# A change to a kernel

A Trainium2 kernel in raw Bass. Each change is traced through the code before it is run; then its result is given, and at the end why.

## The inputs

From the reference program:

~~~python
D_MODEL = 1024
BATCH = 1
SEQ = 2048
DEPTH = 1
GRID_W = 64
CTX_LEN = 256
N_BRANCH = 4
BR_W = D_MODEL // 4
HEAD_DIM = 64
N_HEADS = BR_W // HEAD_DIM
CHUNK = 128
NA_ROWS = 8
NA_COLS = 16
LORA_W = 64
LORA_A = 64
RW_IN = 3 * BR_W + LORA_W + LORA_A
POOL_WINDOWS = (2, 4, 8, 16)
EPS = 1e-6
GN_EPS = 64e-5
IN_COLS = 10 * BR_W + RW_IN + N_BRANCH * D_MODEL
SEGMENTS = (("gm_u", BR_W), ("gm_v", BR_W), ("gm_g", BR_W),
            ("na_q", BR_W), ("na_k", BR_W), ("na_v", BR_W), ("na_g", BR_W),
            ("rw_in", RW_IN), ("rw_g", BR_W),
            ("pl_p", BR_W), ("pl_g", BR_W),
            ("merge", N_BRANCH * D_MODEL))
kernel_name = "hybrid_gmlp_natten_rwkv7_pool_dit"
_drawn_inputs = setup_inputs
def setup_inputs(seed: int = 0) -> dict:
    key = jax.random.key(seed)
    ks = jax.random.split(key, 32)
    f32 = jnp.float32
    def nrm(k, shape, s):
        return jax.random.normal(k, shape, f32) * s
    L, D, H, N = DEPTH, D_MODEL, N_HEADS, HEAD_DIM
    return {
        "x": nrm(ks[0], (BATCH, SEQ, D), 1.0),
        "c": nrm(ks[1], (BATCH, D), 1.0),
        "ctx": nrm(ks[2], (BATCH, CTX_LEN, D), 1.0),
        "c_ctx": nrm(ks[3], (D,), 1.0),
        "ada_w": nrm(ks[4], (L, D, 3 * D), 0.5 * D ** -0.5),
        "ada_b": nrm(ks[5], (L, 3 * D), 0.02),
        "norm_g": 1.0 + nrm(ks[6], (L, D), 0.05),
        "w_in": nrm(ks[7], (L, D, IN_COLS), D ** -0.5),
        "gm_ln_g": 1.0 + nrm(ks[8], (L, H, N), 0.05),
        "gm_ln_b": nrm(ks[9], (L, H, N), 0.02),
        "gm_ws": nrm(ks[10], (L, H, CHUNK, CHUNK), CHUNK ** -0.5),
        "gm_bs": 1.0 + nrm(ks[11], (L, H, CHUNK), 0.05),
        "na_rpb": nrm(ks[12], (L, H, 2 * NA_ROWS - 1, 2 * NA_COLS - 1), 0.1),
        "rw_mu": jax.random.uniform(ks[13], (L, RW_IN), f32, 0.0, 1.0),
        "rw_w0": jax.random.uniform(ks[14], (L, 2, BR_W), f32, -6.0, -1.0),
        "rw_w2": nrm(ks[15], (L, 2, LORA_W, BR_W), 0.1),
        "rw_a0": nrm(ks[16], (L, 2, BR_W), 0.1),
        "rw_a2": nrm(ks[17], (L, 2, LORA_A, BR_W), 0.1),
        "rw_kk": 0.85 + nrm(ks[18], (L, BR_W), 0.05),
        "rw_ka": 1.0 + nrm(ks[19], (L, BR_W), 0.05),
        "rw_rk": nrm(ks[20], (L, H, N), 0.1),
        "rw_gn_g": 1.0 + nrm(ks[21], (L, BR_W), 0.05),
        "rw_gn_b": nrm(ks[22], (L, BR_W), 0.02),
        "pl_w": nrm(ks[23], (L, H, N, N), N ** -0.5),
        "pl_scale": 1.0 + nrm(ks[24], (L, BR_W), 0.1),
        "w_br": nrm(ks[25], (L, N_BRANCH, BR_W, D), BR_W ** -0.5),
        "w_out": nrm(ks[26], (L, D, D), D ** -0.5),
        "final_g": 1.0 + nrm(ks[27], (D,), 0.05),
    }
def setup_inputs(seed=0):
    import zlib
    import numpy as np
    out = dict(_drawn_inputs(seed))
    spreads = {}
    factors = {'ctx': 3.475,
     'c_ctx': 2.74,
     'ada_b': 3.502,
     'norm_g': 3.258,
     'gm_ln_g': 22.473,
     'gm_ln_b': 50.59,
     'gm_bs': 21.47,
     'na_rpb': 200.0,
     'rw_w2': 6.31,
     'rw_a0': 8.0,
     'rw_kk': 199.707,
     'rw_ka': 4.63,
     'rw_gn_g': 51.897,
     'rw_gn_b': 200.0,
     'pl_scale': 16.559}
    for name, (base, spread) in spreads.items():
        noise = np.random.default_rng([zlib.crc32(name.encode()), seed]).standard_normal(out[name].shape)
        drawn = base * np.exp(spread * noise) if base else spread * noise
        out[name] = __import__('jax').numpy.asarray(drawn.astype(out[name].dtype))
    for name, factor in factors.items():
        out[name] = (out[name] * factor).astype(out[name].dtype)
    return out
~~~

## The kernel

This version passes the check below. Parts that the changes do not touch are left out, as marked.

~~~python
import numpy as np
import concourse.bass as bass
from concourse import mybir
from contextlib import ExitStack
F32 = mybir.dt.float32
F32R = mybir.dt.float32r
ALU = mybir.AluOpType
ACT = mybir.ActivationFunctionType
AX = mybir.AxisListType
P = 128
D = 1024
KT = D // P
CTX = 256
SEQ = 2048
NT = CTX + SEQ
BLK = 512
NB = SEQ // BLK
BR = 256
CH = 64
# ... lines 20 to 22 left out
Z_CTX, Z_LAT = 1, CTX + 2
GRID = 64
NDR = 15
T_GU, T_GV, T_GG, T_Q, T_K, T_V, T_NG, T_RW, T_RG, T_PP, T_PG, T_END = 0, 2, 4, 6, 8, 10, 12, 14, 21, 23, 25, 27
# ... lines 27 to 31 left out
        self.sem = ctx.enter_context(nc.semaphore(name))
# ... lines 33 to 41 left out
def front_stage(nc, t, s):
# ... lines 43 to 51 left out
    with ExitStack() as ctx:
        sb = lambda name, shape, dt=F32: ctx.enter_context(nc.sbuf_tensor(name, shape, dt))
        sem = lambda name: ctx.enter_context(nc.semaphore(name))
        with ExitStack() as early:
            ada = early.enter_context(nc.sbuf_tensor("ada", [P, KT, 2 * D], F32))
            x0 = early.enter_context(nc.sbuf_tensor("x_rows_first", [P, 8, D], F32))
        hh, hl = sb("h_hi", [P, 7, 4, BLK], F32R), sb("h_lo", [P, 7, 4, BLK], F32R)
        wh, wl = sb("w_hi", [P, 7, 4, P], F32R), sb("w_lo", [P, 7, 4, P], F32R)
        raw = sb("w_raw", [P, 4, 4, P])
        zs = sb("z_slots", [P, 4, BLK])
        with ExitStack() as early:
            st = early.enter_context(nc.sbuf_tensor("h_stage", [P, KT, HALF], F32))
# ... lines 64 to 70 left out
        late, t2 = xr[:, 2, :], xr[:, 2:4, :].rearrange("p a (b t) -> p (a b) t", t=BLK)
        rows = zs[:, 1, :]
        ps = ctx.enter_context(nc.psum_tensor("proj_ps", [P, 8, BLK], F32))
# ... lines 74 to 86 left out
        w_sum, w_hi, w_lo, p_done = sem("w_sums"), sem("w_hi_ready"), sem("w_lo_ready"), sem("products_done")
# ... lines 88 to 92 left out
        V, A, T, G = nc.vector, nc.scalar, nc.tensor, nc.gpsimd
# ... lines 94 to 221 left out
        def _(act):
# ... lines 223 to 241 left out
            def modulate_first(j):
                for k in range(4, 8):
                    cols = st[:, k, j * BLK:(j + 1) * BLK]
# ... lines 245 to 263 left out
            def gates(turn):
                for q, n in ((Z11, 3), (Z22, 5), (Z21, 6), (Z12, 7)):
                    act.wait_ge(ev, turn * 7 + n)
                    A.activation(zs[:, q, :], zs[:, q, :], ACT.Sigmoid).then_inc(gated, 1)
# ... lines 268 to 370 left out
        def _(dve):
# ... lines 372 to 381 left out
            def modulate_first(j):
                for k in range(4):
                    cols = st[:, k, j * BLK:(j + 1) * BLK]
# ... lines 385 to 706 left out
        self.sem = ctx.enter_context(nc.semaphore(name))
# ... lines 708 to 715 left out
    def after(self, eng, turn, result):
        eng.wait_ge(self.sem, turn * self.each + self.at[result])
# ... lines 718 to 727 left out
def recurrence_local_stage(nc, t, s, chain):
    with ExitStack() as ctx:
        sb = lambda name, shape, dt=F32: ctx.enter_context(nc.sbuf_tensor(name, shape, dt))
        sem = lambda name: ctx.enter_context(nc.semaphore(name))
# ... lines 732 to 745 left out
        X, Z, G = (sb(n, [P, 2, 2, 2, CH]) for n in ("inv", "inv_t", "inv_g"))
# ... lines 747 to 759 left out
        ps = ctx.enter_context(nc.psum_tensor("rw_ps", [P, 8, BLK], F32))
# ... lines 761 to 787 left out
        def units(eng, prologue, unit):
# ... lines 789 to 886 left out
        V, A, T = nc.vector, nc.scalar, nc.tensor
# ... lines 888 to 1045 left out
        def _(act):
            act.wait_ge(consts_set.sem, 8)
            def scaled(n):
# ... lines 1049 to 1143 left out
        def _(pe):
# ... lines 1145 to 1196 left out
            def unit(n, d, nxt):
                done = lambda ins, name: main_p.done(ins, f"{name}{d}")
                def before(results, name):
# ... lines 1200 to 1328 left out
                for g in range(2):
                    for m in range(2):
                        at = g * 256 + m * CH
                        for part in range(3):
                            for q in range(2):
                                for c in range(2):
                                    ch = slice(m * P + q * CH, m * P + (q + 1) * CH)
                                    bh = Bt[half(c), g, ch]
                                    o_p, o_q = (ps[half(q), c, at + i * P:at + i * P + CH] for i in range(2))
# ... lines 1338 to 1348 left out
LATE = 4 * NC_ALL * CH
L_G, L_K, L_Q, L_V = 0, 0, NT, NT + SEQ
L_OUT = L_V + NT
L_BONUS, L_RG, L_BIAS, L_PROBS = L_OUT + BLK, L_OUT + 2 * BLK, L_OUT + 3 * BLK, L_OUT
L_W, L_ROWS = ((0, 2 * D), (0, 4 * D), (0, 6 * D), (1, 4 * D)), 2 * D
L_X, L_FG, L_BHI = 6 * D, 8 * D, 8 * D
def late_part(a, first, width):
    return a[:, :, first:first + width]
def recurrence_stage(nc, t, s):
    with ExitStack() as ctx:
        with ExitStack() as under:
            s["late"] = under.enter_context(nc.sbuf_tensor("late_rows", [P, 2, LATE], F32))
        chain = {"P": ctx.enter_context(nc.sbuf_tensor("chunk_p", [P, 2, NC_ALL, 2, CH], F32)),
                 "Q": ctx.enter_context(nc.sbuf_tensor("chunk_q", [P, 2, NC_ALL, 2, CH], F32)),
                 "tot": ctx.enter_context(nc.sbuf_tensor("chunk_decay", [P, 2, NC_ALL, 2], F32)),
                 "centre": ctx.enter_context(nc.sbuf_tensor("head_centre", [P, P], F32))}
        recurrence_local_stage(nc, t, s, chain)
        recurrence_chain_stage(nc, t, s, chain)
def recurrence_chain_stage(nc, t, s, chain):
    with ExitStack() as ctx:
        sb = lambda name, shape, dt=F32: ctx.enter_context(nc.sbuf_tensor(name, shape, dt))
        sem = lambda name: ctx.enter_context(nc.semaphore(name))
# ... lines 1371 to 1375 left out
        gt, rg = sb("g_in", [P, 2, 2, 2, BLK]), sb("rw_gate", [P, 2, 2, BLK])
        gin = sb("gm_in", [P, 2, 6, BLK])
        sq, rows, dev, gout = sb("norm_sq", [P, 2, BLK]), sb("norm_rows", [P, NCK, BR]), sb("norm_dev", [P, 3, 2, BLK]), sb("gm_out", [P, 2, 2, BLK])
        sums, nx, ny, nt = sb("norm_sums", [P, NK]), sb("norm_var", [P, 2, NK]), sb("norm_root", [P, 2, NK]), sb("norm_step", [P, 2, NK])
        gn = sb("gn_params", [P, 2, 2])
        wt = sb("gm_w_t", [P, 4, P])
        lnp, bs, bf = sb("gm_ln", [P, 2, 2]), sb("gm_bias", [P, 2, P]), sb("gm_bias_all", [P, 2, P])
        ada, ada_bias = sb("ada_gate", [P, 2, D]), sb("ada_gate_bias", [P, KT])
        gsc, grow = sb("silu_c_padded", [P, KT, 32]), sb("gate_row_parts", [P, 2 * P])
        ps = ctx.enter_context(nc.psum_tensor("chain_ps", [P, 8, BLK], F32))
        p_done, s_done = sem("state_products"), sem("states_done")
# ... lines 1387 to 1394 stand in the diff
        gm_n = Results(ctx, nc, "gm_vector_norm", ["sum0", "sum1", "x", "seed", "rows0", "rows1"])
# ... lines 1396 to 1399 left out
        rw_in_a = Results(ctx, nc, "rw_scalar_in", ["gate", "bonus0", "bonus1"])
# ... lines 1401 to 1409 left out
        o_p = Results(ctx, nc, "rw_products", ["o0", "o1"])
# ... lines 1411 to 1413 left out
        V, A, T, G = nc.vector, nc.scalar, nc.tensor, nc.gpsimd
        half = lambda h: slice(h * CH, (h + 1) * CH)
        z = lambda a, c: t["zT"][a:a + 2, :, c].rearrange("m p t -> p m t")
# ... lines 1417 to 1424 stand in the diff
        of_block = lambda b: dev[:, (b + 2) % 3]
# ... lines 1426 to 1433 left out
        def _(sp):
            cols = lambda b: slice(Z_LAT + b * BLK, Z_LAT + (b + 1) * BLK)
            def load_v(b):
                if b >= 2:
                    gm_p.after(sp, b - 2, "rows1")
                sp.dma_start(gin[:, b % 2, 2:4, :], z(T_GV, cols(b))).then_inc(v_in[b % 2], 16)
            def load_ug(b):
                if b >= 2:
                    gm_g.after(sp, b - 2, "ug")
                sp.dma_start(gin[:, b % 2, 0:2, :], z(T_GU, cols(b))).then_inc(ug_in[b % 2], 16)
                sp.dma_start(gin[:, b % 2, 4:6, :], z(T_GG, cols(b))).then_inc(ug_in[b % 2], 16)
            def load_g(b):
                lat = slice(CTX + b * BLK, CTX + (b + 1) * BLK)
                for d in range(2):
                    sp.dma_start(g_of(b)[:, d], t["gT"][d, :, :, lat].rearrange("m p t -> p m t")).then_inc(g_in[b % 2], 16)
            def load_y(b):
                lat = slice(CTX + b * BLK, CTX + (b + 1) * BLK)
                if b < 2:
                    gm_p.after(sp, b + 2, "rows1")
                    gm_g.after(sp, b + 2, "ug")
                else:
                    rw_o.after(sp, b - 2, "o1")
# ... lines 1456 to 1464 stand in the diff
                src = t["ada_w"].rearrange("l (k p) n -> p (l k) n", p=P)[:, 2 * n:2 * n + 2, 2 * D:3 * D]
                sp.dma_start(ada[:], src).then_inc(ada_in, 16)
            def load_na(m, first, name):
                rows = late_part(s["late"], first, NT)
                sp.dma_start(rows[:, :, 0:CTX], z(m, slice(Z_CTX, Z_CTX + CTX))).then_inc(s["na_in"][name], 16)
                sp.dma_start(rows[:, :, CTX:NT], z(m, slice(Z_LAT, Z_LAT + SEQ))).then_inc(s["na_in"][name], 16)
            def store(m, b, n):
                sp.dma_start(t["branchT"][m:m + 2, :, b * BLK:(b + 1) * BLK].rearrange("m p t -> p m t"), gout[:, n % 2]).then_inc(out_stored[n % 2], 16)
            sp.dma_start(wraw, t["gm_ws"].rearrange("l g p q -> p (l g) q")).then_inc(w_in, 16)
# ... lines 1474 to 1479 stand in the diff
            load_v(2)
# ... lines 1481 to 1494 left out
            load_y(0)
            load_gates(0)
            sp.wait_ge(s_done, 4 * 21 + 4)
            load_gates(3)
            gm_v.after(sp, 2, "m1")
            store(0, 2, 2)
# ... lines 1501 to 1514 stand in the diff
            for b in (1, 2):
# ... lines 1516 to 1519 left out
            sp.wait_ge(out_stored[1], 16 * 3)
            sp.wait_ge(out_stored[0], 16 * 4)
        @block.gpsimd
        def _(pool):
# ... lines 1524 to 1540 left out
            def mask_bias():
                masks, bias = s["na_masks"], late_part(s["late"], L_BIAS, NDR * GRID)
                pool.wait_ge(s["na_bias_in"], 16 * 4)
                for h in range(2):
                    w = bias[half(h), :, :].rearrange("p m (r c) -> p m r c", c=GRID)
                    for m in range(2):
                        masks.step(pool, G.affine_select(out=w[:, m, :, 0:GRID - 16], in_=w[:, m, :, 0:GRID - 16], compare_op=ALU.is_ge,
                                                         fill=-1e30, base=8, pattern=[[0, NDR], [1, GRID - 16]], channel_multiplier=-1))
                        masks.step(pool, G.affine_select(out=w[:, m, :, 16:GRID], in_=w[:, m, :, 16:GRID], compare_op=ALU.is_gt,
                                                         fill=-1e30, base=8 - 16, pattern=[[0, NDR], [-1, GRID - 16]], channel_multiplier=1))
            for b in range(NB):
# ... lines 1552 to 1564 stand in the diff
        def _(pe):
            def chain_step(i, d):
# ... lines 1567 to 1602 left out
            def gate(n, i):
# ... lines 1604 to 1632 left out
            def outputs(b, p):
                pe.wait_ge(g_in[b % 2], 32 * (b // 2) + 32)
                if b >= 2:
                    rw_o.after(pe, b - 2, f"o{p}")
                elif b == 0:
                    gm_n.after(pe, NB - 1, f"rows{p}")
                for c in range(8):
                    for d in range(2):
                        for h in range(2):
                            ch = CC + b * 8 + c
                            i = ch if d == 0 else NC_ALL - 1 - ch + CC
                            last = T.matmul(ps[half(h), 6 * (b % 2) + p, c * CH:(c + 1) * CH], state(d, p, i)[half(h), :],
                                            g_of(b)[half(h), d, p, c * CH:(c + 1) * CH], start=(d == 0), stop=(d == 1))
                o_p.done(last, f"o{p}")
            def statistics(b):
                if b:
                    rw_x.after(pe, b - 1, "x")
                for p in range(2):
                    rw_a.after(pe, b, f"sq{p}")
                    for c in range(NCK):
                        at = b * NK + 4 * c + 2 * p
                        last = T.matmul(ps[:, 5, at:at + 2], sq[:, p, c * P:(c + 1) * P], s["heads"][:, 0:P:CH], start=True, stop=True)
                last.then_inc(st_p, 1)
# ... lines 1656 to 1666 left out
            outputs(0, 1)
# ... lines 1668 to 1670 left out
            statistics(0)
            outputs(1, 0)
            outputs(1, 1)
            outputs(2, 0)
            statistics(1)
# ... lines 1676 to 1688 stand in the diff
            root_columns(3)
        @block.scalar
        def _(act):
            def gelu(b, name, of, arrived, n):
                act.wait_ge(arrived, n)
                gm_in_a.done(A.activation(gin[:, b % 2, of:of + 2, :], gin[:, b % 2, of:of + 2, :], ACT.Gelu_apprx_tanh), name)
# ... lines 1695 to 1707 stand in the diff
                for r in range(2):
                    gm_p.after(act, b, f"rows{r}")
# ... lines 1710 to 1713 left out
                    A.copy(wt[:], ps[:, 5, :].rearrange("p (g t) -> p g t", g=4)).then_inc(wt_set, 1)
                if b + 1 < NB:
# ... lines 1716 to 1731 stand in the diff
                    else:
                        gm_n.after(act, NB - 1, f"sum{p}")
                    rw_a.done(A.activation(sq[:, p, :], of_block(b)[:, p, :], ACT.Square), f"sq{p}")
# ... lines 1735 to 1744 left out
            act.wait_ge(gn_in, 32)
            gates(0)
            squares(0)
            gates(1)
# ... lines 1749 to 1759 stand in the diff
            q = late_part(s["late"], L_Q, SEQ)
            for cols in (slice(0, BLK), slice(BLK, SEQ)):
                A.activation(q[:, :, cols], q[:, :, cols], ACT.Copy, scale=CH ** -0.5).then_inc(s["na_q_scaled"], 1)
        @block.vector
        def _(dve):
# ... lines 1765 to 1785 left out
            def scaled(b, p):
# ... lines 1787 to 1793 left out
            def gated(b, p):
                gm_v.after(dve, b, f"s{p}")
                if p == 0:
                    gm_g.after(dve, b, "ug")
                    if b >= 2:
                        dve.wait_ge(out_stored[b % 2], 16)
# ... lines 1800 to 1805 left out
            V.tensor_copy(gsc[:, :, 0], s["mod"][:, 1, 2 * KT:3 * KT]).then_inc(gsc_set, 1)
# ... lines 1807 to 1809 left out
            def set_bias():
                dve.wait_ge(bias_in, 16 * 6)
                dve.wait_ge(wsum_ps, 1)
                for p in range(2):
                    V.scalar_tensor_tensor(bf[:, p, :], ps[:, 5, p * P:(p + 1) * P], lnp[:, 1, p:p + 1], bs[:, p, :], ALU.mult, ALU.add).then_inc(bias_set, 1)
            for b in range(NB):
                for j in range(2 * EACH):
                    chain_step(1 + AHEAD + b * EACH + j // 2, j % 2)
                    late = 0 if b else 4
# ... lines 1819 to 1832 left out
            def summed(b, p):
                if p == 0:
# ... lines 1835 to 1838 left out
                    dve.wait_ge(y_in[b % 2], 16 * (b // 2 + 1))
                o_p.after(dve, b, f"o{p}")
                rw_o.done(V.tensor_tensor(of_block(b)[:, p, :], ps[:, 6 * (b % 2) + p, :], gin[:, b % 2, p, :], ALU.add), f"o{p}")
            def statistics(b):
                if b >= 2:
                    dve.wait_ge(root_a, b - 1)
                dve.wait_ge(st_p, b + 1)
                if b == 2:
                    dve.wait_ge(ada_b_in, 16)
                    dve.wait_ge(gate_ps, NB + 1)
                    by_block = ps[:, 5, 2 * P:4 * P].rearrange("p (m j q) -> p j m q", m=2, q=32)
                    V.tensor_tensor(s["mod"][:, 0, 2 * KT:3 * KT].rearrange("p (j m) -> p j m", m=2), by_block[:, :, :, 0],
                                    ada_bias[:].rearrange("p (j m) -> p j m", m=2), ALU.add)
                seed(lambda ins, name: rw_x.own(dve, b, ins, name), ps[:, 5, b * NK:(b + 1) * NK], GN_EPS, b)
# ... lines 1853 to 1858 left out
            def finished(b):
# ... lines 1860 to 1870 left out
                dve.wait_ge(out_stored[b % 2], 16 * (2 + b // 2))
                rw_v.done(V.tensor_tensor(out_of(b), of_block(b), gate_of(b), ALU.mult), "out")
            def gated_bonus(b):
                rw_in_a.after(dve, GATES.index(b), "bonus1")
                V.tensor_tensor(bonus_of(b), bonus_of(b), gate_of(b), ALU.mult).then_inc(rw_c, 1)
            def gated_values(b):
                rw_in_a.after(dve, GATES.index(b), "bonus1")
                for p in range(2):
                    rw_a.after(dve, b, f"sq{p}")
                    x = of_block(b)[:, p, :]
                    V.scalar_tensor_tensor(x, x, gn[:, 0, p:p + 1], gate_of(b)[:, p, :], ALU.mult, ALU.mult).then_inc(rw_m, 1)
            def rooted(b, values, bonus):
# ... lines 1883 to 1888 left out
                if b < NB - 1:
                    dve.wait_ge(out_stored[b % 2], 16 * (2 + b // 2))
# ... lines 1891 to 1894 left out
            dve.wait_ge(gn_in, 32)
# ... lines 1896 to 1899 left out
            for p in range(2):
                scaled(NB - 1, p)
            for p in range(2):
                gated(NB - 1, p)
            statistics(0)
            summed(1, 0)
            summed(1, 1)
            gated_bonus(3)
            summed(2, 0)
# ... lines 1909 to 1920 stand in the diff
            gated_values(3)
            rooted(3, 1, 0)
def attention_stage(nc, t, s):
    ROWS, KR, BAND = SEQ // GRID, 8, 8 * GRID
    PADW = 2 * GRID - 1
    KEYS = BAND + CTX
    with ExitStack() as ctx:
        sb = lambda name, shape, dt=F32: ctx.enter_context(nc.sbuf_tensor(name, shape, dt))
        sem = lambda name: ctx.enter_context(nc.semaphore(name))
# ... lines 1930 to 1936 left out
        on = s["heads"]
        st = sb("softmax_stats", [P, 4, 2, 3])
        rsum = sb("softmax_rsum", [P, 2])
        EDGE = 8
        pp, s2, s4, s8 = (s["wo_rows"][:, n * (SEQ + 2 * EDGE):(n + 1) * (SEQ + 2 * EDGE)] for n in range(4))
        dd, pg = sb("pool_diff", [P, 2, SEQ]), v[:, :, 0:SEQ]
        edge = sb("pool_edge", [P, 2, 2, EDGE])
        plw, pls = v[:, :, SEQ:SEQ + P], sb("pool_scale", [P, 2])
        ps = ctx.enter_context(nc.psum_tensor("na_ps", [P, 8, BLK], F32))
        pool_in, pg_in, plw_in, plw_set, diff_set = (sem(n) for n in ("pool_in", "pool_gate_in", "pool_w_in", "pool_w_set", "pool_diff_set"))
        pl_ps, pl_out, pl_silu, pl_stored = sem("pool_products"), sem("pool_out_ready"), sem("pool_silu"), s["pl_stored"]
# ... lines 1948 to 1953 left out
        fv = row("front_vector", ["b0", "n0", "b1", "n1"])
        bvc, bvr, bvg = row("turned_context", ["PC"]), row("outputs_scaled", ["r", "o"]), row("outputs_gated", ["g"])
# ... lines 1956 to 1962 stand in the diff
        side = lambda p, h: h if p == 0 else 1 - h
        EDGES = [r for r in range(ROWS) if r < 4 or r > ROWS - 4]
        def place(r):
            start = min(max(r - 4, 0), ROWS - KR)
# ... lines 1967 to 1969 left out
        valid = lambda r: 0 <= r < ROWS
# ... lines 1971 to 1973 left out
        def turned_values(n):
# ... lines 1975 to 1980 stand in the diff
            lat = slice(Z_LAT, Z_LAT + SEQ)
            z = lambda a, c: t["zT"][a:a + 2, :, c].rearrange("m p t -> p m t")
            for p in range(2):
                for h in range(2):
                    sp.dma_start(ng[half(p), side(p, h), :], t["zT"][T_NG + p, half(h), lat]).then_inc(loads["g"], 16)
            sp.dma_start(pp[:, EDGE:EDGE + SEQ], t["zT"][T_PP, :, lat]).then_inc(pool_in, 16)
            sp.dma_start(t["gateRow"].rearrange("(k p) -> p k", p=P), s["mod"][:, 0, 2 * KT:3 * KT]).then_inc(gate_out, 16)
            sp.wait_ge(v_turned, 17)
            sp.dma_start(pg, z(T_PG, lat)).then_inc(pg_in, 16)
            sp.wait_ge(plw_set, 1)
            for g in range(4):
                sp.dma_start(plw[half(g % 2), g // 2, half(g % 2)], t["pl_w"][0, g, :, :]).then_inc(plw_in, 16)
            sp.dma_start(pls[:], t["pl_scale"].rearrange("l (m p) -> p (l m)", p=P)).then_inc(plw_in, 16)
            sp.wait_ge(diff_set, 1)
            sp.dma_start(pp[:, EDGE:EDGE + SEQ], t["zT"][T_PP + 1, :, lat]).then_inc(pool_in, 16)
            for first, end in PARTS:
                if first == PARTS[1][0]:
                    sp.wait_ge(gate_out, 16)
                    fp.after(sp, D // GRID - 1, "S")
                    sp.dma_start(q[:, 0, 0:D], t["gateRow"].rearrange("(a d) -> a d", a=1).to_broadcast([P, D])).then_inc(gate_in, 16)
                    sp.wait_ge(diff_set, 2)
                    for m in range(KT):
                        sp.dma_start(s["wo_rows"][:, m * D:(m + 1) * D], t["w_out"][0, m * P:(m + 1) * P, :]).then_inc(s["wo_in"], 16)
                if end == ROWS:
                    fp.after(sp, ROWS - 1, "S")
                    sp.wait_ge(scaled, KT)
# ... lines 2007 to 2018 left out
            for b in range(NB):
                sp.wait_ge(pl_out, b + 1)
                c = slice(b * BLK, (b + 1) * BLK)
                sp.dma_start(t["branchT"][6:8, :, c].rearrange("m p t -> p m t"), pg[:, :, c]).then_inc(pl_stored, 16)
        @block.gpsimd
        def _(pool):
            nc.gpsimd.memset(wins[:, :, :, BAND:KEYS], 0.0).then_inc(wins_zero, 1)
            def set_window(r):
                win = place(r)[2]
                nc.gpsimd.tensor_copy(wins[:, window(r), :, 0:BAND], bias[:, :, win:win + BAND]).then_inc(win_set, 1)
# ... lines 2029 to 2035 left out
            nc.gpsimd.memset(plw, 0.0).then_inc(plw_set, 1)
# ... lines 2037 to 2046 left out
            G = nc.gpsimd
            W = SEQ + 2 * EDGE
            mid = slice(EDGE, EDGE + SEQ)
            for p in range(2):
                pool.wait_ge(pool_in, 16 * (p + 1))
                step(G.tensor_tensor(s2[:, 1:W], pp[:, 0:W - 1], pp[:, 1:W], ALU.add))
                step(G.tensor_tensor(s4[:, 2:W - 1], s2[:, 1:W - 2], s2[:, 3:W], ALU.add))
                if p:
                    step(G.tensor_tensor(s8[:, 4:W - 3], s4[:, 2:W - 5], s4[:, 6:W - 1], ALU.add))
                    step(G.tensor_tensor(s2[half(1), 8:W - 7], s8[half(1), 4:W - 11], s8[half(1), 12:W - 3], ALU.add))
                for h, src in enumerate((s8, s2) if p else (s2, s4)):
                    c, w = half(h), 2 << (2 * p + h)
                    for sd, cols in ((0, slice(EDGE, 2 * EDGE)), (1, slice(SEQ, SEQ + EDGE))):
                        step(G.tensor_tensor(src[c, cols], src[c, cols], edge[c, p, sd, :], ALU.mult))
                    step(G.tensor_scalar(src[c, mid], src[c, mid], 1.0 / w, None, ALU.mult))
# ... lines 2062 to 2070 stand in the diff
                fv.after(act, r, f"n{p}")
                if p == 0 and r >= 2:
# ... lines 2073 to 2103 left out
            for b in range(NB):
                c = slice(b * BLK, (b + 1) * BLK)
                A.activation(pg[:, :, c], pg[:, :, c], ACT.Silu).then_inc(pl_silu, 1)
        @block.vector
        def _(dve):
            def front(r, p):
# ... lines 2110 to 2113 left out
                fv.own(dve, r, V.tensor_tensor_reduce(out=sall[:, p, :], in0=ps[:, 2 * p:2 * p + 2, :].rearrange("p b k -> p (b k)")[:, 0:KEYS],
                                                      in1=wins[:, window(r), p, :], scale=1.0, scalar=-3e38, op0=ALU.add, op1=ALU.max,
                                                      accum_out=x[:, 0:1]), f"b{p}")
                fv.done(V.tensor_scalar(x[:, 1:2], x[:, 0:1], -1.0, None, ALU.mult), f"n{p}")
# ... lines 2118 to 2123 stand in the diff
            v_copy(1)
            front(0, 1)
            for n in range(3, V_TURNS, 2):
                v_copy(n)
            for n in STEPS:
                if valid(n - 3):
                    r = n - 3
                    if r == 0:
                        dve.wait_ge(silu_done, 1)
# ... lines 2133 to 2138 stand in the diff
                    front(n, 0)
                    front(n, 1)
                if valid(n - 2):
# ... lines 2142 to 2145 left out
                    by_pair = rsum[:, :].rearrange("p (m o) -> p m o", o=1).to_broadcast([P, 2, CH])
                    bvr.done(V.tensor_tensor(on[:].rearrange("p (m c) -> p m c", m=2), ps[:, 7, 0:P].rearrange("p (m c) -> p m c", m=2),
                                             by_pair, ALU.mult), "o")
# ... lines 2149 to 2168 stand in the diff
                start = place(r)[0]
                pe.wait_ge(q_scaled, 1 if (r + 1) * GRID <= BLK else 2)
                if r >= 1:
                    fv.after(pe, r - 1, "b1")
# ... lines 2173 to 2215 left out
            def pool_products(b):
                if b == 0:
# ... lines 2218 to 2227 stand in the diff
            turn_values()
            for n in STEPS:
# ... lines 2230 to 2235 left out
                if n >= ROWS and n < ROWS + 2:
# ... lines 2237 to 2242 left out
def merge_and_output_stage(nc, t, s):
    NP, NTT = 4, SEQ // P
    with ExitStack() as ctx:
        sb = lambda name, shape, dt=F32: ctx.enter_context(nc.sbuf_tensor(name, shape, dt))
        sem = lambda name: ctx.enter_context(nc.semaphore(name))
# ... lines 2248 to 2252 left out
        gate, br, w = s["merge_gate"], s["merge_rows"], s["merge_w"]
        b_lo, w_lo = merge_rows_of(s["late_lo"]), [merge_w_of(s["late_lo"], i) for i in range(4)]
        y, y_hi, y_lo = split("y", [P, KT, BLK])
        b_hi, w_hi = (s["late_lo"][:, 1, L_BHI:L_BHI + D].rearrange("p (k t) -> p k t", k=2), sb("mb_hi", [P, 2, BLK], F32R)[:]), sb("mw_hi", [P, 4, 2, D], F32R)
# ... lines 2257 to 2260 left out
        ps = ctx.enter_context(nc.psum_tensor("late_ps", [P, 4, 2, BLK], F32))
        w_in, w_h, w_l = s["w_in"], sem("w_hi_ready"), sem("w_lo_ready")
        b_in, b_h, b_l = s["rows_in"], sem("b_hi_ready"), sem("b_lo_ready")
        wo_h, wo_l = sem("wo_hi_ready"), sem("wo_lo_ready")
        gate_in = s["gate_in"]
        units, gated, added = sem("merge_products"), sem("gated"), sem("y_added")
# ... lines 2267 to 2274 left out
        V, A, T = nc.vector, nc.scalar, nc.tensor
# ... lines 2276 to 2281 left out
        def _(sp):
# ... lines 2283 to 2291 left out
            for n in range(NB):
                for i in range(4):
                    for p in range(NP):
                        if p == 3 and (n, i) < (NB - 1, 2):
                            sp.wait_ge(units, 16 * n + 4 * i + 4)
# ... lines 2297 to 2375 left out
        def _(dve):
# ... lines 2377 to 2379 left out
            def split_b(n, i):
                dve.wait_ge(b_h, 4 * n + i + 1)
                V.tensor_tensor(b_lo[:, i % 2, :, :], br[:, i % 2, :, :], plain(b_hi[i % 2]), ALU.subtract).then_inc(b_l, 1)
# ... lines 2383 to 2388 left out
            def multiply(n, i, p):
                dve.wait_ge(gate_in[p][i % 2], 32 * n + 16 * (i // 2) + 16)
                dve.wait_ge(units, 16 * n + 4 * i + p + 1)
                to = gate(p) if i else pair(y, p)
                V.tensor_tensor(to, gate(p), ps[:, p, :, :], ALU.mult).then_inc(gated, 1)
            def add(n, i, p):
# ... lines 2395 to 2397 left out
                V.tensor_tensor(pair(y, p), pair(y, p), gate(p), ALU.add).then_inc(added, 1)
# ... lines 2399 to 2441 left out
            for b in range(2):
                cols = slice(b * BLK, (b + 1) * BLK)
# ... lines 2444 to 2447 left out
                end_v.step(dve, V.tensor_tensor(xr[:, 1, cols], xr[:, 1, cols], ps[:, 3, b, :], ALU.add))
            dve.wait_ge(end_a.sem, 4)
            end_v.step(dve, V.reciprocal(rs[:, 1:2], rt[:, 1:2]))
            end_v.step(dve, V.scalar_tensor_tensor(xr[:, 1, :], xr[:, 1, :], rs[:, 1:2], fg, ALU.mult, ALU.mult))
# ... lines 2452 to 2457 stand in the diff
                    pe.wait_ge(b_l, 4 * n + i + 1)
# ... lines 2459 to 2462 left out
                for c in range(2):
                    cols = slice((2 * p + c) * P, (2 * p + c + 1) * P)
# ... lines 2465 to 2469 left out
                last.then_inc(units, 1)
# ... lines 2471 to 2486 left out
            def tile(n, q):
                rows = slice(q * P, (q + 1) * P)
                pe.wait_ge(gated, 16 * n + 13 + q)
                if (n, q) == (NB - 1, 3):
                    for b in range(2):
                        for k in range(KT):
                            o, cols = ps[:, q, b, :], slice(b * BLK, (b + 1) * BLK)
# ... lines 2494 to 2498 left out
                else:
                    for k in range(KT):
                        if q == 0 and k % 2 == 0:
                            pe.wait_ge(y_l, 4 * n + k // 2 + 1)
                        for b in range(2):
                            o, cols = ps[:, q, b, :], slice(b * BLK, (b + 1) * BLK)
# ... lines 2505 to 2519 left out
def late_stages(nc, t, s):
    EDGE = 8
    with ExitStack() as ctx:
        sem = lambda name: ctx.enter_context(nc.semaphore(name))
        s["late_lo"] = ctx.enter_context(nc.sbuf_tensor("late_lo", [P, 2, LATE], F32R))
        with ExitStack() as under:
            s["wo_rows"] = under.enter_context(nc.sbuf_tensor("wo_rows", [P, 4 * (SEQ + 2 * EDGE)], F32))
        s["wo_lo"] = ctx.enter_context(nc.sbuf_tensor("wo_lo", [P, KT, D], F32R))
        ctx.enter_context(nc.sbuf_tensor("wo_rows_end", [P, 8 * EDGE], F32))
        s["merge_gate"] = lambda p: s["late"][:, p // 2, p % 2 * D:(p % 2 + 1) * D].rearrange("p (c t) -> p c t", c=2)
        s["merge_rows"], s["merge_w"] = merge_rows_of(s["late"]), [merge_w_of(s["late"], i) for i in range(4)]
        s["wo_in"] = sem("wo_in")
        s["gate_in"] = [[sem(f"gate_in{p}{par}") for par in range(2)] for p in range(4)]
# ... lines 2533 to 2540 left out
    half, first = L_W[i]
# ... lines 2542 to 2561 left out
        sem = lambda name: ctx.enter_context(nc.semaphore(name))
# ... lines 2563 to 2586 left out
~~~

## The check

Each version is built for the chip and then run in the instruction-level simulator with its race detector on. The run must end, and the outputs must be finite and agree with the reference within bounds. A version can fail by a data race, a semaphore race, a deadlock, NaN or inf, wrong values, a read of memory that it has not written, or a refusal by the build. The simulator fills memory that was never written with NaN and refuses most reads of bytes that still belong to an earlier tile. The race detector takes semaphore waits and drains, with what follows from them, as order. Queue order serves between TensorE's matmuls and transposes, except in the row-tile case below; on another engine it does not order a compute instruction's write after an earlier compute instruction's read, whatever the distance. It also counts as data races, when nothing orders them, two engines on one PSUM bank and 32-partition quadrant, reads included; two matmuls from different row tiles of one tiling mode into one bank and quadrant; and two Pool instructions in which different Q7 cores both read or both write the same 16 partitions, the cores being counted from each operand's start partition. A wait on an engine's compute instruction covers its earlier compute instructions. Most reads of SBUF or PSUM bytes last written under another tensor's name are refused, padding included.

## Change 1, to the kernel above

~~~diff
--- before.py
+++ after.py
@@ -1387,8 +1387,8 @@
         ada_in, ada_b_in, gate_ps, gate_row, gsc_set = (sem(n) for n in ("ada_gate_in", "ada_gate_bias_in", "gate_products", "gate_row_set", "silu_c_set"))
         w_in, bias_in, gn_in = sem("gm_w_in"), sem("gm_bias_in"), sem("gn_in")
         wt_ps, wt_set, wsum_ps, bias_set = (sem(n) for n in ("gm_w_turned", "gm_w_set", "gm_w_sums", "gm_bias_set"))
-        v_in, ug_in, g_in, y_in, b_in, out_stored = ([sem(f"{n}{i}") for i in range(2)] for n in ("gm_v_in", "gm_ug_in", "g_in", "rw_y_in", "rw_bonus_in", "out_stored"))
-        b3_in = sem("rw_last_bonus_in")
+        v_in, ug_in, g_in, y_in, out_stored = ([sem(f"{n}{i}") for i in range(2)] for n in ("gm_v_in", "gm_ug_in", "g_in", "rw_y_in", "out_stored"))
+        b_in = [sem(f"rw_gates_in{b}") for b in range(NB)]
         newton = [f"n{i}{x}" for i in range(3) for x in "abcd"]
         gm_in_a = Results(ctx, nc, "gm_scalar_in", ["v", "u"])
         gm_a = Results(ctx, nc, "gm_scalar", ["sq0", "sq1", "g"])
@@ -1417,8 +1417,8 @@
         by_head = lambda a: a.rearrange("p (k j) -> p k j", j=CH)
         spread = lambda a: a.rearrange("p (k o) -> p k o", o=1).to_broadcast([P, a.shape[1], CH])
         flat = lambda a: a.rearrange("p a b -> p (a b)")
-        bonus_of = lambda b: late_part(s["late"], L_BONUS, BLK) if b == NB - 1 else gin[:, b % 2, 4:6, :]
-        gate_of = lambda b: late_part(s["late"], L_RG, BLK) if b == NB - 1 else rg[:, b % 2]
+        bonus_of = lambda b: late_part(s["late"], L_BONUS, BLK) if b == NB - 1 else gt[:, 0, 0] if b == 2 else gin[:, b, 4:6, :]
+        gate_of = lambda b: late_part(s["late"], L_RG, BLK) if b == NB - 1 else gt[:, 0, 1] if b == 2 else rg[:, b]
         g_of = lambda b: (late_part(s["late"], L_G + (b - 2) * 2 * BLK, 2 * BLK).rearrange("p d (m t) -> p d m t", m=2) if b >= 2
                           else gt[:, b])
         out_of = lambda b: late_part(s["late"], L_OUT, BLK) if b == NB - 1 else gout[:, b % 2]
@@ -1456,9 +1456,8 @@
                 sp.dma_start(gin[:, b % 2, 0:2, :], t["yT"][0, :, :, lat].rearrange("m p t -> p m t")).then_inc(y_in[b % 2], 16)
             def load_gates(b):
                 lat = slice(CTX + b * BLK, CTX + (b + 1) * BLK)
-                arrived = b3_in if b == NB - 1 else b_in[b % 2]
-                sp.dma_start(bonus_of(b), t["bonusT"][:, :, lat].rearrange("m p t -> p m t")).then_inc(arrived, 16)
-                sp.dma_start(gate_of(b), z(T_RG, cols(b))).then_inc(arrived, 16)
+                sp.dma_start(bonus_of(b), t["bonusT"][:, :, lat].rearrange("m p t -> p m t")).then_inc(b_in[b], 16)
+                sp.dma_start(gate_of(b), z(T_RG, cols(b))).then_inc(b_in[b], 16)
             def load_ada(n):
                 if n:
                     sp.wait_ge(gate_ps, n)
@@ -1474,6 +1473,13 @@
             load_v(0)
             load_ug(0)
             load_ada(0)
+            for n, name in enumerate(("gm_ln_g", "gm_ln_b")):
+                sp.dma_start(lnp[:, n, :], t[name].rearrange("l (m h) n -> (h n) (l m)", h=2)).then_inc(bias_in, 16)
+            for g in range(4):
+                sp.dma_start(bs[half(g % 2), g // 2, :], t["gm_bs"][0, g:g + 1, :].to_broadcast([CH, P])).then_inc(bias_in, 16)
+            sp.dma_start(ada_bias[:], t["ada_b"].rearrange("l (m p) -> p (l m)", p=P)[:, 2 * KT:3 * KT]).then_inc(ada_b_in, 16)
+            sp.dma_start(gn[:, 0, :], t["rw_gn_g"].rearrange("l (m p) -> p (l m)", p=P)).then_inc(gn_in, 16)
+            sp.dma_start(gn[:, 1, :], t["rw_gn_b"].rearrange("l (m p) -> p (l m)", p=P)).then_inc(gn_in, 16)
             load_v(1)
             load_ug(1)
             load_g(0)
@@ -1501,14 +1507,15 @@
             load_y(1)
             load_gates(1)
             sp.wait_ge(s_done, 4 * (STEPS + 1))
+            o_p.after(sp, 0, "o1")
+            load_gates(2)
+            load_y(2)
             sp.dma_start(late_part(s["late"], L_Q, SEQ), z(T_Q, slice(Z_LAT, Z_LAT + SEQ))).then_inc(s["na_in"]["q"], 16)
-            load_y(2)
             gm_v.after(sp, 3, "m1")
             store(0, 3, 3)
+            load_y(3)
             load_na(T_V, L_V, "v")
-            load_y(3)
             rw_v.after(sp, 0, "out")
-            load_gates(2)
             store(4, 0, NB)
             o_p.after(sp, 3, "o1")
             load_na(T_K, L_K, "k")
@@ -1552,13 +1559,12 @@
                 if b == NB - 2:
                     pool.wait_ge(s_done, 4 * 21 + 4)
                     load_na_bias()
-                if b == NB - 1:
-                    mask_bias()
                 roots(gm_g, b, lambda: gm_n.after(pool, b, "seed"), (nx[:, b % 2], ny[:, b % 2]))
                 gm_a.after(pool, b, "g")
                 gm_in_a.after(pool, b, "u")
                 gm_v.earlier(pool, b, "m1")
                 gm_g.done(G.tensor_tensor(dev[:, 1], gin[:, b % 2, 0:2, :], gin[:, b % 2, 4:6, :], ALU.mult), "ug")
+            mask_bias()
             for b in range(NB - 1):
                 roots(rw_g, b, lambda: rw_x.after(pool, b, "seed"), (nx[:, b % 2], ny[:, b % 2]))
         @block.tensor
@@ -1676,13 +1682,13 @@
             root_columns(0)
             outputs(2, 1)
             outputs(3, 0)
-            outputs(3, 1)
             pe.wait_ge(gate_row, 1)
             rw_x.after(pe, 1, "x")
             for m in range(2):
                 last = T.transpose(ps[:, 5, 2 * P + m * P:2 * P + (m + 1) * P], grow[:, m * P:(m + 1) * P], s["ident"][:])
             last.then_inc(gate_ps, 1)
             statistics(2)
+            outputs(3, 1)
             root_columns(1)
             statistics(3)
             root_columns(2)
@@ -1695,13 +1701,6 @@
             def gelus(b):
                 gelu(b, "v", 2, v_in[b % 2], 16 * (b // 2 + 1))
                 gelu(b, "u", 0, ug_in[b % 2], 32 * (b // 2 + 1))
-            for n, name in enumerate(("gm_ln_g", "gm_ln_b")):
-                act.dma_start(lnp[:, n, :], t[name].rearrange("l (m h) n -> (h n) (l m)", h=2)).then_inc(bias_in, 16)
-            for g in range(4):
-                act.dma_start(bs[half(g % 2), g // 2, :], t["gm_bs"][0, g:g + 1, :].to_broadcast([CH, P])).then_inc(bias_in, 16)
-            act.dma_start(ada_bias[:], t["ada_b"].rearrange("l (m p) -> p (l m)", p=P)[:, 2 * KT:3 * KT]).then_inc(ada_b_in, 16)
-            act.dma_start(gn[:, 0, :], t["rw_gn_g"].rearrange("l (m p) -> p (l m)", p=P)).then_inc(gn_in, 16)
-            act.dma_start(gn[:, 1, :], t["rw_gn_b"].rearrange("l (m p) -> p (l m)", p=P)).then_inc(gn_in, 16)
             gelu(0, "v", 2, v_in[0], 16)
             gelu(0, "u", 0, ug_in[0], 32)
             for b in range(NB):
@@ -1716,16 +1715,13 @@
                     gelus(b + 1)
                 gm_a.done(A.activation(gin[:, b % 2, 4:6, :], gin[:, b % 2, 4:6, :], ACT.Silu), "g")
             def gates(b):
-                if b == NB - 1:
-                    act.wait_ge(b3_in, 32)
-                else:
-                    act.wait_ge(b_in[b % 2], 32 * (b // 2 + 1))
+                act.wait_ge(b_in[b], 32)
                 rw_in_a.done(A.activation(gate_of(b), gate_of(b), ACT.Silu), "gate")
                 for p in range(2):
                     bonus = bonus_of(b)[:, p, :]
                     rw_in_a.done(A.activation(bonus, bonus, ACT.Identity, bias=gn[:, 1, p:p + 1]), f"bonus{p}")
-            def squares(b, pairs=(0, 1)):
-                for p in pairs:
+            def squares(b):
+                for p in range(2):
                     rw_o.after(act, b, f"o{p}")
                     if b:
                         act.wait_ge(st_p, b)
@@ -1749,11 +1745,10 @@
             gates(3)
             squares(1)
             spread_roots(0)
+            gates(2)
             squares(2)
             spread_roots(1)
-            squares(3, (0,))
-            gates(2)
-            squares(3, (1,))
+            squares(3)
             spread_roots(2)
             spread_roots(3)
             act.wait_ge(s["na_in"]["q"], 16)
@@ -1909,12 +1904,12 @@
             statistics(1)
             finished(0)
             summed(2, 1)
+            gated_bonus(2)
             summed(3, 0)
+            statistics(2)
             summed(3, 1)
-            statistics(2)
+            gated_values(2)
             finished(1)
-            gated_values(2)
-            gated_bonus(2)
             statistics(3)
             last_roots()
             rooted(2, 0, 1)
@@ -1956,7 +1951,6 @@
         bs = row("back_scalar", ["P0", "P1"])
         bt, bo, bot = row("probs_turned", ["T0", "T1", "TC"]), row("values_done", ["O"]), row("outputs_turned", ["OT"])
         stored, gate_out, gate_in, scaled = s["na_stored"], sem("gate_row_out"), sem("gate_rows_in"), sem("wo_scaled")
-        SCALED = 23
         block = ctx.enter_context(nc.Block())
         V, A, T = nc.vector, nc.scalar, nc.tensor
         half = lambda h: slice(h * CH, (h + 1) * CH)
@@ -1975,6 +1969,7 @@
             w = value_rows(n).shape[1]
             return ps[:, 4 + n % 4, 0:w * BR].rearrange("p (a c) -> p a c", c=BR)
         STEPS = range(ROWS + 3)
+        POOLED = (0, 2, 4, 0)
         PARTS = ((0, 16), (16, 28), (28, ROWS))
         @block.sync
         def _(sp):
@@ -2062,9 +2057,16 @@
                     last = G.tensor_tensor(dd[c, p, :], src[c, mid], pp[c, mid], ALU.subtract)
                     step(last)
                 pool.sem_inc(diff_set, 1)
-            for r, before in ((ROWS - 3, 2), (ROWS - 2, 3), (ROWS - 1, ROWS - 3)):
+            for r, before in ((ROWS - 3, 2), (ROWS - 2, 3)):
                 fv.after(pool, before, "b1")
                 set_window(r)
+            pool.wait_ge(gate_in, 16)
+            pool.wait_ge(s["wo_in"], 16 * KT)
+            for k in range(KT):
+                rows = s["wo_rows"][:, k * D:(k + 1) * D]
+                G.tensor_tensor(rows, rows, q[:, 0, 0:D], ALU.mult).then_inc(scaled, 1)
+            fv.after(pool, ROWS - 3, "b1")
+            set_window(ROWS - 1)
         @block.scalar
         def _(act):
             def exps(r, p):
@@ -2118,6 +2120,15 @@
             def v_copy(n):
                 dve.wait_ge(v_turned, n + 1)
                 V.tensor_copy(value_rows(n), turned_values(n)).then_inc(v_copied[1], 1)
+            def pooled(b):
+                if b == 0:
+                    dve.wait_ge(plw_in, 16 * 5)
+                dve.wait_ge(pl_silu, b + 1)
+                dve.wait_ge(pl_ps, b + 1)
+                for p in range(2):
+                    gate = pg[:, p, b * BLK:(b + 1) * BLK]
+                    last = V.scalar_tensor_tensor(gate, ps[:, POOLED[b] + p, :], pls[:, p:p + 1], gate, ALU.mult, ALU.mult)
+                last.then_inc(pl_out, 1)
             dve.wait_ge(wins_zero, 1)
             dve.wait_ge(win_set, 1)
             front(0, 0)
@@ -2133,6 +2144,8 @@
                     bot.after(dve, r, "OT")
                     cols = ng[:, :, r * GRID:(r + 1) * GRID]
                     bvg.done(V.tensor_tensor(cols, ps[:, 7, BR:BR + P].rearrange("c (h q) -> c h q", h=2), cols, ALU.mult), "g")
+                    if r == ROWS - 2:
+                        pooled(0)
                 if n and valid(n):
                     order = [0, 1, 4, 2, 3] + list(range(ROWS - 3, ROWS))
                     dve.wait_ge(win_set, order.index(n if n in EDGES else 4) + 1)
@@ -2149,20 +2162,8 @@
                 if valid(n - 1):
                     bt.after(dve, n - 1, "TC")
                     bvc.done(V.tensor_copy(prt[:, (n - 1) % 2, :, BAND:KEYS], ps[:, 6, :].rearrange("p (m c) -> p m c", m=2)), "PC")
-                if SCALED <= n < SCALED + KT:
-                    if n == SCALED:
-                        dve.wait_ge(gate_in, 16)
-                        dve.wait_ge(s["wo_in"], 16 * KT)
-                    rows = s["wo_rows"][:, (n - SCALED) * D:(n - SCALED + 1) * D]
-                    V.tensor_tensor(rows, rows, q[:, 0, 0:D], ALU.mult).then_inc(scaled, 1)
-            dve.wait_ge(plw_in, 16 * 5)
-            for b in range(NB):
-                dve.wait_ge(pl_silu, b + 1)
-                dve.wait_ge(pl_ps, b + 1)
-                for p in range(2):
-                    gate = pg[:, p, b * BLK:(b + 1) * BLK]
-                    last = V.scalar_tensor_tensor(gate, ps[:, 2 * (b % 2) + p, :], pls[:, p:p + 1], gate, ALU.mult, ALU.mult)
-                last.then_inc(pl_out, 1)
+            for b in range(1, NB):
+                pooled(b)
         @block.tensor
         def _(pe):
             def scores(r):
@@ -2218,10 +2219,10 @@
                     pe.wait_ge(diff_set, 2)
                     pe.wait_ge(plw_in, 16 * 5)
                     fv.after(pe, ROWS - 1, "b1")
-                if b >= 2:
-                    pe.wait_ge(pl_out, b - 1)
+                if b == NB - 1:
+                    pe.wait_ge(pl_out, 1)
                 for p in range(2):
-                    last = T.matmul(ps[:, 2 * (b % 2) + p, :], plw[:, p, :], dd[:, p, b * BLK:(b + 1) * BLK], start=True, stop=True)
+                    last = T.matmul(ps[:, POOLED[b] + p, :], plw[:, p, :], dd[:, p, b * BLK:(b + 1) * BLK], start=True, stop=True)
                 last.then_inc(pl_ps, 1)
             pe.wait_ge(loads["k"], 32)
             scores(0)
@@ -2452,6 +2453,21 @@
         @block.tensor
         def _(pe):
             def unit(n, i, p):
+                if (n, i, p) == (0, 0, 0):
+                    parts = [(c, k) for c in range(2) for k in range(2)]
+                    col = lambda c: slice(c * P, (c + 1) * P)
+                    pe.wait_ge(w_h, 1)
+                    pe.wait_ge(b_h, 1)
+                    for c, k in parts:
+                        T.matmul(ps[:, 0, c, :], w_hi[:, 0, k, col(c)], b_hi[0][:, k, :], start=(k == 0), stop=False)
+                    pe.wait_ge(w_l, 1)
+                    for c, k in parts:
+                        T.matmul(ps[:, 0, c, :], w_lo[0][:, k, col(c)], b_hi[0][:, k, :], start=False, stop=False)
+                    pe.wait_ge(b_l, 1)
+                    for c, k in parts:
+                        last = T.matmul(ps[:, 0, c, :], w_hi[:, 0, k, col(c)], b_lo[:, 0, k, :], start=False, stop=(k == 1))
+                    last.then_inc(units, 1)
+                    return
                 if n == 0 and p % 2 == 0:
                     pe.wait_ge(w_l, 2 * i + p // 2 + 1)
                 if p == 0:
~~~

### Trace

1. Hunks in order.
- Chain semaphores: `b_in` becomes four semaphores, `b3_in` goes.
- `bonus_of(2)`/`gate_of(2)` move to `gt[:, 0, 0]`/`gt[:, 0, 1]`.
- `load_gates` counts on `b_in[b]`.
- SP takes over ACT's nine parameter DMAs (`bias_in`, `ada_b_in`, `gn_in`).
- SP tail: `load_gates(2)` moves up behind `o_p.after(sp, 0, "o1")`; `load_y(2)`, `load_y(3)` move up.
- Pool: `mask_bias()` moves after the loop.
- PE: `outputs(3, 1)` goes behind `statistics(2)`.
- ACT: DMAs removed, `gates` has one wait, `gates(2)` precedes `squares(2)`.
- DVE: `gated_bonus(2)`, `statistics(2)`, `gated_values(2)` move.
- Attention: `SCALED` scaling moves from DVE to Pool; `pooled(b)` uses banks `POOLED=(0,2,4,0)`, and block 0 runs inside the loop.
- Merge: a special path for `unit(0, 0, 0)`.

2. Semaphore values. Each `load_gates(b)` gives `b_in[b]` two increments of 16, and `act.wait_ge(b_in[b], 32)` is the full total, so no partial count can satisfy it. The moved DMAs still give `bias_in` 2+4 = 6 increments (wait 96), `gn_in` 2 (wait 32), `ada_b_in` 1 (wait 16). They sit behind `load_v(0)`, `load_ug(0)`, `load_ada(0)`, none of which waits for index 0. `half` and `lnp` exist in the enclosing scope. Nothing here blocks.

3. Do gate and bonus rows of block 2 overwrite `gt[:, 0]` while it is read? `gt` is [P, 2, 2, 2, BLK], so `gt[:, 0, 0]` is [P, 2, BLK], the shape of the old slot. Its readers are `outputs(0, 0)` and `outputs(0, 1)` through `g_of(0)`. SP waits for o1 of turn 0, the last matmul of the later call, and that covers the earlier one. `g_of(1)` is `gt[:, 1]`, and blocks 2 and 3 read `late`. The bytes are written by DMA before ACT reads them. The line `o_p.after(sp, 0, "o1")` settles it.

4. Can that SP wait deadlock? `outputs(0, p)` needs `g_in[0]` at 32 (loaded earlier), the states (SP has just waited `s_done`), and `gm_n` rows of turn 3. Turn 3's v and u loads, `y_in`, and the stores of blocks 0 to 2 are issued before. What SP does afterwards (`store(0, 3, 3)`, q) is not needed by `outputs(0)`. `load_y(2)` then waits for `rw_o` of 0, from DVE's summation of block 0, which needs y(0). `load_y(3)` waits for `rw_o` of 1, needing y(1), loaded. No cycle.

5. The reordered chain engines. PE: statistics(1), root_columns(0), outputs(2,1), outputs(3,0), transposes, statistics(2), outputs(3,1), root_columns(1), statistics(3). DVE: statistics(1), finished(0), summed(2,1), gated_bonus(2), summed(3,0), statistics(2), summed(3,1), gated_values(2), finished(1). ACT: gates(3), squares(1), spread_roots(0), gates(2), squares(2), spread_roots(1), squares(3).
- `gated_bonus(2)` waits for ACT's gates(2), which stands behind spread_roots(0); root_columns(0), which needs that spread, PE reaches after statistics(1). statistics(1) needs `rw_x` of 0 and squares(1), both free of later DVE work.
- DVE statistics(2) waits `root_a` at 1, `st_p` at 3, `gate_ps` at 5. PE supplies the last two after outputs(3,0), which needs `rw_o` of 1 only. PE statistics(2) needs squares(2), which needs summed(2,1), issued before. The old PE order would have done as well.
- summed(3,1) waits o1 of 3, after PE statistics(2); squares(3) then follows with `st_p` at 3.
So the three queues advance.

6. Result orders. `o_p` still goes o0, o1 per turn. `rw_in_a` turns remain 0, 1, 3, 2, so `GATES.index` (its definition left out) needs no new order. `rw_c` still gets block 3 then 2, `rw_m` 2 then 3, matching `rooted(2, 0, 1)` and `rooted(3, 1, 0)`. `gated_values(2)` overwrites each half p of dev[:, 1] only after `rw_a.after(dve, 2, f"sq{p}")`; finished(1) uses dev[:, 0]. Banks: outputs(3,1) writes bank 7 while DVE reads bank 5 (statistics) or 6 (summed). Different banks, so the collision rule in the Trainium skill's PSUM page is not met.

7. Pool's `mask_bias` later. It waits `na_bias_in` at 64, loaded at b = 2. The bias lies at columns 8192 to 9152 of `late`, apart from L_RG (7680 to 8192) and below LATE = 9216. The root work it delays depends on nothing later on Pool. Each select passes through `masks.step`, whose body is left out; the first selects are on partitions 0 to 63 and the last on 64 to 127, with roots following, as when the call stood before turn 3's roots. No fault is shown by the printed lines.

8. Scaling on Pool. `G.tensor_tensor(rows, rows, q[:, 0, 0:D], ALU.mult)` is all SBUF, F32, start partition 0, so the same Q7 core serves the same partitions each time, and the eight row sets are disjoint. `wait_ge(gate_in, 16)` and `wait_ge(s["wo_in"], 16 * KT)` cover the DMAs. Could Pool block them? They need `diff_set` at 2, which Pool gives earlier, and `fp` of row 15, which needs no edge window beyond row 3's. Windows 29 and 30 are set before the wait, and window 31 comes after, needing only b1 of 29. DVE's row 31 waits `win_set` at 8, the eighth set. SP waits `scaled` at KT = 8 at end == ROWS, by which time nothing on Pool needs SP. `q` is not reloaded before that wait on the lines shown. This closes.

9. `pooled(0)` on DVE at r == 30, so n = 33. It waits `plw_in` at 80 (four squares and `pls`), `pl_silu` 1, `pl_ps` 1. Is there a cycle? ACT's Silu follows its row loop, whose last work is row 31's probability copies, fed by PE at n = 32 and by DVE at n = 32 or before. pool_products(0) waits b1 of 31 (DVE, n = 31) and is called from PE's `if n >= ROWS and n < ROWS + 2` branch; its body is left out, but two calls fit n = 32 and 33. DVE's later duty, row 31's scaling, is not awaited by either. A call at n = 32 precedes everything PE needs from DVE at n = 33.

10. PSUM of the products. Block 0: banks 0, 1; block 1: 2, 3; block 2: 4, 5; block 3: 0, 1 behind `pl_out` at 1. Banks 4 and 5 held turned probabilities; are they free? In the earlier kernel block 2 waited `pl_out` at 1, which DVE gave only after its whole loop, row 31's OT included. So PE must call pool_products(2) after its own row 31 values and turn, or that version would hang. The values of row 31 consume ACT's P0 and P1 copies, so PE has already waited for the last readers of banks 4 and 5. Bank 6 and 7 are untouched. The `pl_out` wait closes banks 0 and 1.

11. Merge `unit(0, 0, 0)`. Banks ps[:, 0, 0] and ps[:, 0, 1] are separate 2 KiB banks. In each, k = 0 of the first phase has `start`, later products have none, and `stop` is at k = 1 of the third. Terms: hi·hi, lo·hi, hi·lo, 12 matmuls, columns 0 to 255, as p = 0 requires. Waits: `w_l` 1 is the value the general path uses at i = 0, p = 0; `b_l` 1 likewise; `b_h` 1 is what `split_b(0, 0)` itself awaits. On PE `w_h` 1 is new, like `b_h` 1; the increments of `w_h` are left out; `w_l` counts two halves per branch and the first half covers p = 0. Unit (0,0,1) skips the `w_l` wait, but PE has already waited. `units` rises to 1 once. The waits left out at 2459 to 2462 are not needed for a first use of the banks as far as shown.

12. Weighing: no printed line yields a race, cycle or missing write. The riskiest new access is the block 2 gate DMA into `gt[:, 0]`, closed by `o_p.after(sp, 0, "o1")`; next are the block 2 products in banks 4 and 5, closed by PE's place after row 31. The remaining doubt is the granularity of `w_h` and the lines left out. The forecast is a pass.

Verdict before the run: it passes the check (chance of passing: 82 in 100).

### Result

The version passed the check. It also gave the right result on a Trainium2 chip.

## Why change 1 passed

A near version failed with a semaphore race:

~~~text
SemaphoreRace: SP (I-14913) increments semaphore 207:rw_bonus_in0 from 32 to 48 and is not ordered after Activation (I-16087)'s wait for it >= 32, which can be met by SP (I-14899) (incremented it to 16), SP (I-14900) (incremented it to 32) and also by SP (I-14900) (incremented it to 32) and this update: on hardware the wait may pass after either.
~~~

From that version to this one:

~~~diff
--- before.py
+++ after.py
@@ -1388,6 +1388,6 @@
         w_in, bias_in, gn_in = sem("gm_w_in"), sem("gm_bias_in"), sem("gn_in")
         wt_ps, wt_set, wsum_ps, bias_set = (sem(n) for n in ("gm_w_turned", "gm_w_set", "gm_w_sums", "gm_bias_set"))
-        v_in, ug_in, g_in, y_in, b_in, out_stored = ([sem(f"{n}{i}") for i in range(2)] for n in ("gm_v_in", "gm_ug_in", "g_in", "rw_y_in", "rw_bonus_in", "out_stored"))
-        b3_in = sem("rw_last_bonus_in")
+        v_in, ug_in, g_in, y_in, out_stored = ([sem(f"{n}{i}") for i in range(2)] for n in ("gm_v_in", "gm_ug_in", "g_in", "rw_y_in", "out_stored"))
+        b_in = [sem(f"rw_gates_in{b}") for b in range(NB)]
         newton = [f"n{i}{x}" for i in range(3) for x in "abcd"]
         gm_in_a = Results(ctx, nc, "gm_scalar_in", ["v", "u"])
@@ -1457,7 +1457,6 @@
             def load_gates(b):
                 lat = slice(CTX + b * BLK, CTX + (b + 1) * BLK)
-                arrived = b3_in if b == NB - 1 else b_in[b % 2]
-                sp.dma_start(bonus_of(b), t["bonusT"][:, :, lat].rearrange("m p t -> p m t")).then_inc(arrived, 16)
-                sp.dma_start(gate_of(b), z(T_RG, cols(b))).then_inc(arrived, 16)
+                sp.dma_start(bonus_of(b), t["bonusT"][:, :, lat].rearrange("m p t -> p m t")).then_inc(b_in[b], 16)
+                sp.dma_start(gate_of(b), z(T_RG, cols(b))).then_inc(b_in[b], 16)
             def load_ada(n):
                 if n:
@@ -1717,8 +1716,5 @@
                 gm_a.done(A.activation(gin[:, b % 2, 4:6, :], gin[:, b % 2, 4:6, :], ACT.Silu), "g")
             def gates(b):
-                if b == NB - 1:
-                    act.wait_ge(b3_in, 32)
-                else:
-                    act.wait_ge(b_in[b % 2], 32 * (b // 2 + 1))
+                act.wait_ge(b_in[b], 32)
                 rw_in_a.done(A.activation(gate_of(b), gate_of(b), ACT.Silu), "gate")
                 for p in range(2):
~~~

Block 2's gate and bonus loads now stand far earlier on SP, behind `o_p.after(sp, 0, "o1")`. That wait shows that PE has read `gt[:, 0]`. It does not show that ACT has passed its wait for block 0's gates, which ACT takes in `gates(0)`.

The near version kept `b_in[b % 2]`, so blocks 0 and 2 shared `rw_bonus_in0`. ACT awaited 32 there. SP's I-14899 and I-14900 brought it to 16 and 32, and I-14913, likely the first load of block 2, was ordered neither after those two increments nor after ACT's I-16087, so it could add its 16 before they had all arrived and before I-16087 had passed. Different increments could then meet the one wait, which the message calls a semaphore race; the rule comes from the message. The Trainium skill's DMA page gives the hardware ground: DMAs in flight that share a semaphore can fill one another's counts.

`b_in = [sem(f"rw_gates_in{b}") for b in range(NB)]` gives each block its own semaphore. Each receives two increments of 16, and `act.wait_ge(b_in[b], 32)` needs both.

In the kernel before the change, sharing was protected by `rw_v.after(sp, 0, "out")` ahead of `load_gates(2)`: block 0's output uses the gate that ACT had already activated.

The trace in hindsight. The forecast was right. Step 2 decided it: one semaphore per block, two increments of 16, a wait at the full 32. It did not say why the old sharing had become unsafe.

Step 5 is false in "which needs `rw_o` of 1 only": `outputs(3, 0)` also waits `g_in[1]` at 32 * (3 // 2) + 32 = 64. The conclusion stands.

Steps 7, 9, 10 and 11 rested partly on left-out lines: the body of `masks.step`, the calls of pool_products and the increments of `w_h`. The pass settles those doubts for the check, and the chip run gave the right result.

To carry over. When a load is moved earlier on a queue, check whether its completion semaphore is shared with an earlier load of which the new position follows neither the completion nor the waiter; the wait that frees the buffer need not order either.
